# Reordering of the down-projection entries in the feed-forward phases, with the residual scratch homes adjusted to match

A Trainium2 kernel in Tile, reviewed for correctness before it was run.

## The reference

~~~python
import math
import jax, jax.numpy as jnp
from jax import lax
import numpy as np
D_MODEL = 1024
BATCH = 1
SEQ = 512
DEPTH = 2
N_MIXERS = 2
N_GLA_LAYERS = (DEPTH + 1) // 2
N_SB_LAYERS = DEPTH // 2
D_FF = 2816
EPS = 1e-6
GLA_HEADS = 4
GLA_DK = D_MODEL // 2
GLA_DV = D_MODEL
GLA_HK = GLA_DK // GLA_HEADS
GLA_HV = GLA_DV // GLA_HEADS
GLA_GATE_RANK = 16
GLA_GATE_TAU = 16.0
GLA_CHUNK = 64
GLA_IN_COLS = GLA_DK + GLA_DK + GLA_DV + GLA_DV + GLA_GATE_RANK
SB_HEADS = 16
SB_HD = D_MODEL // SB_HEADS
SB_QBLOCK = 128
SB_IN_COLS = 3 * D_MODEL
kernel_name = "hybrid_gla_stickbreaking_macaron"
def rmsnorm(x, g):
    xf = x.astype(jnp.float32)
    y = xf * lax.rsqrt(jnp.mean(xf * xf, axis=-1, keepdims=True) + EPS)
    return (y * g.astype(jnp.float32)).astype(x.dtype)
def swiglu(h, w_gate, w_up, w_down):
    return (jax.nn.silu(h @ w_gate) * (h @ w_up)) @ w_down
def gla_mixer(h, w_in, w_gk2, b_gk, o_norm, w_out):
    B, S, _ = h.shape
    nc = S // GLA_CHUNK
    proj = h @ w_in
    q, k, v, g, gk_lr = jnp.split(
        proj, [GLA_DK, 2 * GLA_DK, 2 * GLA_DK + GLA_DV, 2 * GLA_DK + 2 * GLA_DV], axis=-1)
    log_a = jax.nn.log_sigmoid((gk_lr @ w_gk2 + b_gk).astype(jnp.float32)) / GLA_GATE_TAU
    def to_chunks(t, d):
        return t.astype(jnp.float32).reshape(B, nc, GLA_CHUNK, GLA_HEADS, d).transpose(1, 0, 3, 2, 4)
    qc = to_chunks(q, GLA_HK) * (GLA_HK ** -0.5)
    kc = to_chunks(k, GLA_HK)
    vc = to_chunks(v, GLA_HV)
    bc = jnp.cumsum(to_chunks(log_a, GLA_HK), axis=3)
    causal = jnp.tril(jnp.ones((GLA_CHUNK, GLA_CHUNK), dtype=bool))
    def step(state, inp):
        q_t, k_t, v_t, b_t = inp
        o_inter = jnp.einsum('bhtk,bhkv->bhtv', q_t * jnp.exp(b_t), state)
        diff = b_t[:, :, :, None, :] - b_t[:, :, None, :, :]
        decay = jnp.exp(jnp.where(causal[:, :, None], diff, -jnp.inf))
        scores = jnp.einsum('bhtk,bhtsk,bhsk->bhts', q_t, decay, k_t)
        o_intra = jnp.einsum('bhts,bhsv->bhtv', scores, v_t)
        b_last = b_t[:, :, -1, :]
        k_dec = k_t * jnp.exp(b_last[:, :, None, :] - b_t)
        state = jnp.exp(b_last)[..., None] * state + jnp.einsum('bhsk,bhsv->bhkv', k_dec, v_t)
        return state, o_inter + o_intra
    state0 = jnp.zeros((B, GLA_HEADS, GLA_HK, GLA_HV), jnp.float32)
    _, o = lax.scan(step, state0, (qc, kc, vc, bc))
    o = o.transpose(1, 0, 3, 2, 4).reshape(B, S, GLA_HEADS, GLA_HV)
    o = rmsnorm(o, o_norm).reshape(B, S, GLA_DV)
    o = o.astype(h.dtype) * jax.nn.silu(g)
    return o @ w_out
def sb_mixer(h, w_in, w_out):
    B, S, _ = h.shape
    nb = S // SB_QBLOCK
    q, k, v = jnp.split(h @ w_in, 3, axis=-1)
    def heads(t):
        return t.reshape(B, S, SB_HEADS, SB_HD).transpose(0, 2, 1, 3)
    q, k, v = heads(q), heads(k), heads(v)
    q_blocks = q.reshape(B, SB_HEADS, nb, SB_QBLOCK, SB_HD).transpose(2, 0, 1, 3, 4)
    s_pos = jnp.arange(S)
    scale = 1.0 / math.sqrt(SB_HD)
    def block(args):
        idx, q_blk = args
        z = jnp.einsum('bhtd,bhsd->bhts', q_blk, k).astype(jnp.float32) * scale
        t_pos = idx * SB_QBLOCK + jnp.arange(SB_QBLOCK)
        mask = s_pos[None, :] < t_pos[:, None]
        sp = jnp.where(mask, jax.nn.softplus(z), 0.0)
        rem = lax.cumsum(sp, axis=3, reverse=True) - sp
        weights = jnp.where(mask, jnp.exp(jax.nn.log_sigmoid(z) - rem), 0.0)
        return jnp.einsum('bhts,bhsd->bhtd', weights.astype(v.dtype), v)
    o = lax.map(block, (jnp.arange(nb), q_blocks))
    o = o.transpose(1, 0, 3, 2, 4).reshape(B, S, D_MODEL)
    return o @ w_out
def setup_inputs(seed: int = 0) -> dict:
    key = jax.random.key(seed)
    ks = jax.random.split(key, 24)
    f32 = jnp.float32
    def nrm(k, shape, fan_in, gain=1.0):
        return jax.random.normal(k, shape, f32) * (gain * fan_in ** -0.5)
    def gain(k, shape):
        return 1.0 + 0.02 * jax.random.normal(k, shape, f32)
    return {
        "x": jax.random.normal(ks[0], (BATCH, SEQ, D_MODEL), f32),
        "ffn1_norm": gain(ks[1], (DEPTH, D_MODEL)),
        "ffn1_w_gate": nrm(ks[2], (DEPTH, D_MODEL, D_FF), D_MODEL),
        "ffn1_w_up": nrm(ks[3], (DEPTH, D_MODEL, D_FF), D_MODEL),
        "ffn1_w_down": nrm(ks[4], (DEPTH, D_FF, D_MODEL), D_FF),
        "mix_norm": gain(ks[5], (DEPTH, D_MODEL)),
        "ffn2_norm": gain(ks[6], (DEPTH, D_MODEL)),
        "ffn2_w_gate": nrm(ks[7], (DEPTH, D_MODEL, D_FF), D_MODEL),
        "ffn2_w_up": nrm(ks[8], (DEPTH, D_MODEL, D_FF), D_MODEL),
        "ffn2_w_down": nrm(ks[9], (DEPTH, D_FF, D_MODEL), D_FF),
        "gla_w_in": nrm(ks[10], (N_GLA_LAYERS, D_MODEL, GLA_IN_COLS), D_MODEL),
        "gla_w_gk2": nrm(ks[11], (N_GLA_LAYERS, GLA_GATE_RANK, GLA_DK), GLA_GATE_RANK),
        "gla_b_gk": 0.1 * jax.random.normal(ks[12], (N_GLA_LAYERS, GLA_DK), f32),
        "gla_o_norm": gain(ks[13], (N_GLA_LAYERS, GLA_HV)),
        "gla_w_out": nrm(ks[14], (N_GLA_LAYERS, GLA_DV, D_MODEL), GLA_DV),
        "sb_w_in": nrm(ks[15], (N_SB_LAYERS, D_MODEL, SB_IN_COLS), D_MODEL),
        "sb_w_out": nrm(ks[16], (N_SB_LAYERS, D_MODEL, D_MODEL), D_MODEL),
        "final_norm": gain(ks[17], (D_MODEL,)),
    }
def reference(x, ffn1_norm, ffn1_w_gate, ffn1_w_up, ffn1_w_down, mix_norm,
              ffn2_norm, ffn2_w_gate, ffn2_w_up, ffn2_w_down,
              gla_w_in, gla_w_gk2, gla_b_gk, gla_o_norm, gla_w_out,
              sb_w_in, sb_w_out, final_norm):
    for i in range(DEPTH):
        x = x + 0.5 * swiglu(rmsnorm(x, ffn1_norm[i]), ffn1_w_gate[i], ffn1_w_up[i], ffn1_w_down[i])
        h = rmsnorm(x, mix_norm[i])
        j = i // N_MIXERS
        if i % N_MIXERS == 0:
            y = gla_mixer(h, gla_w_in[j], gla_w_gk2[j], gla_b_gk[j], gla_o_norm[j], gla_w_out[j])
        else:
            y = sb_mixer(h, sb_w_in[j], sb_w_out[j])
        x = x + y.astype(x.dtype)
        x = x + 0.5 * swiglu(rmsnorm(x, ffn2_norm[i]), ffn2_w_gate[i], ffn2_w_up[i], ffn2_w_down[i])
    return rmsnorm(x, final_norm)
_drawn_inputs = setup_inputs
def setup_inputs(seed=0):
    import zlib
    import numpy as np
    out = dict(_drawn_inputs(seed))
    spreads = {}
    factors = {'ffn1_norm': 3.835, 'ffn2_norm': 5.783, 'gla_o_norm': 15.75, 'final_norm': 8.246}
    for name, (base, spread) in spreads.items():
        noise = np.random.default_rng([zlib.crc32(name.encode()), seed]).standard_normal(out[name].shape)
        drawn = base * np.exp(spread * noise) if base else spread * noise
        out[name] = __import__('jax').numpy.asarray(drawn.astype(out[name].dtype))
    for name, factor in factors.items():
        out[name] = (out[name] * factor).astype(out[name].dtype)
    return out
~~~

## The kernel before

This version passed the check below.

Parts that the change does not touch are left out, as marked.

~~~python
from contextlib import ExitStack
import numpy as np
import concourse.bass as bass
import concourse.tile as tile
from concourse import mybir
from concourse.masks import make_identity
from concourse._compat import with_exitstack
F32 = mybir.dt.float32
F32R = mybir.dt.float32r
BF16 = mybir.dt.bfloat16
U8 = mybir.dt.uint8
AF = mybir.ActivationFunctionType
ALU = mybir.AluOpType
PSUM = bass.MemoryType.PSUM
P = 128
T = 512
D = 1024
KD = D // P
FF = 2816
NT = T // P
EPS = 1e-6
LEVELS = (64, 32, 16, 8, 4, 2, 1)
NEG = -1.0e30
# ... lines 24 to 30 left out
def decoder(ctx: ExitStack, tc: tile.TileContext, a: dict, out: bass.AP):
    nc = tc.nc
    cp = ctx.enter_context(tc.tile_pool(name="cp", bufs=1))
    xp = ctx.enter_context(tc.tile_pool(name="xp", bufs=1))
    np_ = ctx.enter_context(tc.tile_pool(name="np", bufs=8))
    wp = ctx.enter_context(tc.tile_pool(name="wp", bufs=4))
    sp = ctx.enter_context(tc.tile_pool(name="sp", bufs=1))
    pp = ctx.enter_context(tc.tile_pool(name="pp", bufs=1, space=PSUM))
# ... lines 39 to 41 left out
    def psum(name, tag=None):
# ... lines 43 to 45 left out
        return pp.tile([P, T], F32, tag=tag, bufs=banks[tag], name=name)
    ident = cp.tile([P, P], F32, name="ident")
    make_identity(nc, ident)
    gT = cp.tile([P, 51], F32, name="gT")
    nc.vector.memset(gT[:, 50:51], 1.0)
    ones = gT[:, 50:51].to_broadcast([P, P])
    one_r = cp.tile([P, 16], F32R, name="one_r")[:, 0:1]
    ones_r = one_r.to_broadcast([P, P])
    xs = [xp.tile([P, T], F32, name=f"x{k}") for k in range(KD)]
    def mm(ps, l, r, first, last):
        st["pe"] = nc.tensor.matmul(ps, l, r, start=first, stop=last).ins
        recent.append(st["pe"])
    recent = []
    def mm3(ps, wh, wl, mh, ml, first, last):
        mm(ps, wh, turns(mh), first, False)
        mm(ps, wl, turns(mh), False, False)
        mm(ps, wh, turns(ml), False, last)
    class Chunk:
# ... lines 64 to 67 left out
        def load(self):
            if self.t is None:
                if self.pool is not None:
                    self.t = self.pool.tile([P, self.n, self.m], F32, tag="raw0", bufs=4, name="raw0")
                elif self.few:
                    self.t = st["few"].tile([P, self.n, self.m], F32, tag="rawd", bufs=2, name="rawd")
                else:
                    self.t = wp.tile([P, self.n, self.m], F32, tag="raw", bufs=2, name="raw")
                nc.sync.dma_start(self.t, self.src)
            return self.t
    def behind(ins):
        return tc.issue_after(ins) if ins is not None else ExitStack()
    class Entry:
        def __init__(self, units, body):
# ... lines 82 to 90 left out
        def split(self, after=None):
            if self.W is None:
                self.W = []
                for r, (_, _, n, m) in zip(self.view(), self.units):
                    self.W.append(self.parts(r, n, m, after or self.casts_behind))
        def parts(self, r, n, m, after):
            few = n * m < 1024
            if few:
                h, l = (
                    st["few"].tile([P, n * m], F32R, tag="v" + t, bufs=1, name="w" + t) for t in "hl"
                )
            else:
                h, l = (wp.tile([P, n * m], F32R, tag="w" + t, bufs=4, name="w" + t) for t in "hl")
            h, l = (t.rearrange("p (n m) -> p n m", m=m) for t in (h, l))
            pieces = r if isinstance(r, tuple) else (r,)
            for i, part in enumerate(pieces):
                k = slice(i * n // len(pieces), (i + 1) * n // len(pieces))
                with behind(after):
                    nc.scalar.copy(h[:, k], part)
                nc.vector.tensor_tensor(out=l[:, k], in0=part, in1=h[:, k].bitcast(F32), op=ALU.subtract)
            return h, l
    class Feed:
        def __init__(self):
            self.q, self.pos, self.cur = [], 0, None
        def start(self):
            i = self.pos
            self.pos += 1
            used, v = 0, self.q[i].v or {}
            for e in self.q[i : i + 3]:
                if not e.open or e.v is not None and "copied" not in e.v:
                    break
                used += sum(n * m >= 1024 for _, _, n, m in e.units)
# ... lines 123 to 135 left out
        def halves(self, n, end=None):
            while n > 0:
                if self.cur is None:
                    if self.pos == end:
# ... lines 140 to 145 left out
        def finish(self):
            if self.cur is not None:
                for _ in self.cur:
                    pass
                self.cur = None
        def entries(self, n, ordered=False):
            self.finish()
            for _ in range(n):
                body, more = self.start(), True
                while more:
                    with tc.issue_after(st["pe"]) if ordered else ExitStack():
                        more = next(body, self) is not self
    def ahead():
        return tc.high_priority(4000)
# ... lines 160 to 162 left out
    def feat(ch, f, evac, tag=None, defer=None):
        def body(W):
            (wh, wl), = W
            ps = psum("ps_f", tag)
            for part in (range(u, u + KD // 4) for u in range(0, KD, KD // 4)):
                for i in part:
                    k = st["made"][i]
                    mm3(ps, wh[:, k], wl[:, k], st["h"][k], st["l"][k], i == 0, i == KD - 1)
                if part[-1] == KD - 1:
                    if defer is None:
                        evac(ps)
# ... lines 174 to 178 left out
    def tok(w, c0, evac, tag=None):
# ... lines 180 to 201 left out
        )
    def back(w, r0, nf, hs, scale, nxt, late=0, tags=(None,) * 8):
        for dh in range(2):
            accs = []
# ... lines 206 to 212 left out
            def done(m, dh=dh, accs=accs):
# ... lines 214 to 217 left out
                )
                if nxt is not None:
                    nxt(k)
            def acc(m, dh=dh, accs=accs):
                if m == len(accs):
                    accs.append(psum("ps_b", tags[dh * 4 + m]))
                return accs[m]
            def prod(W, u, kk, m, f, acc=acc):
                wh, wl = W[u]
                s = slice(m * P, (m + 1) * P)
                mm3(acc(m), wh[:, kk, s], wl[:, kk, s], hs[f][0], hs[f][1], f == 0, f == nf - 1)
            if nf == KD and late:
                def body(W, prod=prod, done=done):
                    for ms in ((0, 1), (2, 3)):
# ... lines 232 to 259 left out
    def down(w, r0, nf, hs, part, nxt, late=0, homes=()):
        nd = KD // nf
        src = w[r0 : r0 + nf * P, part * nd * P : (part + 1) * nd * P]
        ch = Chunk(src.rearrange("(f p) c -> p f c", p=P), nf, nd * P)
        ch.few = True
        def body(W):
            (wh, wl), = W
            acc = []
            def prod(m, fs):
                if m == len(acc):
                    acc.append(psum("ps_d"))
                s = slice(m * P, (m + 1) * P)
                for f in fs:
                    mm3(acc[m], wh[:, f, s], wl[:, f, s], hs[f][0], hs[f][1], f == 0, f == nf - 1)
            if late:
                for m in range(nd):
                    prod(m, range(nf - late))
            for m in range(nd):
                prod(m, range(nf - late if late else 0, nf))
                ps = acc[m]
                k = part * nd + m
                if m < len(homes):
                    d = sp.tile([P, T], F32, tag=homes[m], name="d")
# ... lines 283 to 289 left out
                ).ins
                if nxt is not None:
                    nxt(k)
                yield
        feed.q.append(Entry([(ch, lambda t: t, nf, nd * P)], body))
    def seven_down(pool, w, r0, hs, part, nxt=None):
        H = T // 2
        lower, upper = (
            Chunk(w[r0 : r0 + 4 * P, c : c + 256].rearrange("(f p) c -> p f c", p=P), 4, 256)
            for c in (part * 256, 512 + part * 256)
        )
        lower.few = upper.few = True
# ... lines 302 to 305 left out
        def sums_12(_):
            a11, _, a21, a22 = halves()
            s = v["s12"] = pool().tile([P, 4, 256], F32, tag="s", bufs=4, name="s12")
# ... lines 309 to 311 left out
        def sums_34(_):
            a11, a12, a21, _ = halves()
            s = v["s34"] = pool().tile([P, 4, 256], F32, tag="s", bufs=4, name="s34")
# ... lines 315 to 317 left out
        def prod(ps, w, k0, m, b, first):
            for c in range(2):
                bh, bl = (turns(t) for t in hs[c][b])
                wh, wl = (t[:, k0 + c, m * P : (m + 1) * P] for t in w)
                for n, (l_, r_) in enumerate(((wh, bh), (wl, bh), (wh, bl))):
                    st["pe"] = nc.tensor.matmul(
                        ps, l_, r_, start=first and c + n == 0, stop=c == 1 and n == 2, skip_group_check=True
                    ).ins
        def add(m, up, col, ps):
            x = pair(xs[part * 2 + m + 4 * up][:, col * H : col * H + H])
            return nc.vector.scalar_tensor_tensor(out=x, in0=ps, scalar=0.5, in1=x, op0=ALU.mult, op1=ALU.add).ins
        def low_34(k0, added):
# ... lines 330 to 338 left out
        def body_1(W):
# ... lines 340 to 355 left out
            if v["second"].W is None:
                v["second"].view()
                v["second"].W = [tuple(wp.tile([P, 4, 256], F32R, tag="w" + t, bufs=4, name="w" + t) for t in "hl")]
# ... lines 359 to 371 left out
        def body_2(W):
            (s,) = W
            ws, qs = v["w"], v["q"]
            u3 = pool().tile([P, 2, H], F32, tag="c", bufs=1, name="u3")
# ... lines 376 to 382 left out
            for m in range(2):
                add(m, 0, 1, flat(qs[m]))
                if nxt is not None:
                    nxt(part * 2 + m)
            yield
            for m in range(2):
                prod(ws[m], v["a2"], 2, m, "t4", False)
                add(m, 1, 0, flat(ws[m]))
                if nxt is not None:
                    nxt(part * 2 + m + 4)
            yield
        units = [(lower, lambda t: halves()[0], 2, 256), (lower, sums_12, 4, 256), (lower, lambda t: halves()[1::2], 4, 256)]
# ... lines 395 to 398 left out
        feed.q[-1].v = v
    def back_tok(w, r0, nf, hs, done):
        units = []
        for dh in range(2):
# ... lines 403 to 406 left out
        def body(W):
            for i in range(NT):
                s = slice(i * P, (i + 1) * P)
                for dh in range(2):
                    cuts = (0, 256, 512) if (i, dh) == (NT - 1, 1) else (0, 512)
                    for c0, c1 in zip(cuts, cuts[1:]):
                        ps = psum("ps_bt")[:, 0 : c1 - c0]
                        c = slice(c0, c1)
                        for f in range(nf):
                            wh, wl = W[dh * (nf // 2) + f // 2]
                            hh, hl = hs[f]
                            mh, ml = turns(wh[:, f % 2, c]), turns(wl[:, f % 2, c])
                            mm(ps, hh[:, s], mh, f == 0, False)
# ... lines 420 to 425 left out
    def sumsq(k):
        if k == 0:
            st["ss"] = sp.tile([P, T], F32, tag="ss", name="ss")
            nc.scalar.activation(st["ss"], xs[k], AF.Square)
        else:
            sq = sp.tile([P, T], F32, tag="sq", name="sq")
            nc.scalar.activation(sq, xs[k], AF.Square)
            nc.vector.tensor_tensor(out=st["ss"], in0=st["ss"], in1=sq, op=ALU.add)
    def prep(k, gi):
# ... lines 435 to 437 left out
        h = np_.tile([P, T], F32R, tag="xh", name="xh")
        l = np_.tile([P, T], F32R, tag="xl", name="xl")
# ... lines 440 to 454 left out
    def rstd_1(sums, more):
        y = sp.tile([P, 1], F32, tag="ry", bufs=2, name="ry")
        nc.scalar.activation(y, sums, AF.Sqrt, bias=more)
        v = sp.tile([P, 1], F32, tag="rq", bufs=2, name="rv")
        nc.vector.tensor_tensor(out=v, in0=sums, in1=more, op=ALU.add)
        r = sp.tile([P, 1], F32, tag="r4", bufs=2, name="r1")
# ... lines 461 to 464 left out
    def rstd(sums, n):
        v = sp.tile([P, n], F32, tag="rv", bufs=2, name="rv")
        nc.vector.tensor_scalar(out=v, in0=sums, scalar1=1.0 / D, scalar2=EPS, op0=ALU.mult, op1=ALU.add)
        y = sp.tile([P, n], F32, tag="ry", bufs=2, name="ry")
        st["sqrt"] = nc.scalar.activation(y, v, AF.Sqrt).ins
        nc.vector.reciprocal(y, y)
        q = sp.tile([P, n], F32, tag="rq", bufs=2, name="rq")
# ... lines 472 to 474 left out
        r4 = sp.tile([P, n], F32, tag="r4", bufs=2, name="r4")
        nc.vector.tensor_tensor(out=r4, in0=y, in1=q, op=ALU.mult)
        return r4
    def stats_b(tag=None):
        ps = psum("ps_R", tag)
        dgs = sp.tile([P, T], F32, tag="ss", name="dg")
# ... lines 481 to 488 left out
        st["R"] = sp.tile([P, T], F32, tag="sq", name="R")
        nc.vector.tensor_copy(st["R"], ps)
    def sums_wide(pool, after):
        ss = st["ss"]
        h = sp.tile([P, T], F32R, tag="sq", name="sh")
        nc.scalar.copy(h, ss)
        l = pool.tile([P, T], F32R, tag="t", name="sl")
        nc.vector.tensor_tensor(out=l, in0=ss, in1=h.bitcast(F32), op=ALU.subtract)
        st["wide"] = ps = psum("ps_R")
        for r, ins, first in ((h, after[0], True), (l, after[1], False)):
            with tc.high_priority(100), tc.issue_after(ins):
                mm(ps, ones_r, turns(r), first, not first)
    def rstd_wide():
        ps = st["wide"]
        v = sp.tile([P, T], F32, tag="ss", name="v")
# ... lines 504 to 506 left out
        y = st["R"] = sp.tile([P, T], F32, tag="sq", name="R")
# ... lines 508 to 512 left out
    def two_halves(between=None):
        feed.finish()
        g = [feed.start(), feed.start()]
        for i in range(3):
            for n, x in enumerate(g):
                next(x, None)
                next(x, None)
                if between is not None and (i, n) == (1, 0):
                    between((recent[-4], recent[-1]))
    def new_norm():
# ... lines 523 to 530 left out
    def act(o, i, fn, **kw):
        with tc.issue_after(st["tab"]):
            st["last"] = nc.scalar.activation(o, i, fn, **kw).ins
    class FFN:
        GROUPS = ((0, 2), (2, 4), (4, 6), (6, 8), (8, 9), (9, 11))
        NORMED, SEVEN, AHEAD = 6, 2, 2
        DOWN_SEVEN = (1, 3, 5)
        SEVEN_UP = (2, 3, 4, 5, 6, 7, 8, 9, 10)
        HOMES = {0: ("d",), 2: ("d",), 4: ("d", "ss", "sq")}
        def __init__(self, wg, wu, wd, gi, nxt, first=False, last=False):
            self.gi, self.normed = gi, False
            self.down_seven = self.DOWN_SEVEN[: 2 if last else 3]
            self.after_ffn = bool(phases) and isinstance(phases[-1], FFN)
            self.defer, self.gates = [], []
            self.lead = []
            self.hs = [[] for _ in self.GROUPS]
            base, downs, late = len(feed.q), [], []
            self.sums_by, self.last_up = 10**6, None
            for group, (c0, c1) in enumerate(self.GROUPS):
                slots, put = 2 * (c1 - c0), 0
                if group == 1:
                    for put in range(self.AHEAD):
                        down(*downs[put][:6], late=put == 0, homes=homes)
                    put = self.AHEAD
                for i in range(slots):
                    c, f = c0 + i // 2, i % 2
                    if f == 0:
                        g, u = Chunk(cols(wg, c * 256, 256), KD, 256), Chunk(cols(wu, c * 256, 256), KD, 256)
                    d = self.defer if i == 0 and c == 0 else None
                    f_ = f
                    if first and c == 0:
                        g, u = (Chunk(cols(w, f * P, P), KD, P) for w in (wg, wu))
                        self.lead += [g, u]
                        f_ = 0
                    if c >= self.SEVEN:
                        if f == 0:
                            self.sums_by = min(self.sums_by, len(feed.q) - base)
                            self.seven(g)
                            if c == self.SEVEN:
                                self.opens = feed.q[-2:]
                                for e in self.opens:
                                    e.open = False
                    elif c not in self.SEVEN_UP:
                        feat(g, f_, self.evac_g, defer=d)
                    elif f == 0:
                        feat(g, 0, self.evac_g), feat(g, 1, self.evac_g)
                        self.sums_by = min(self.sums_by, len(feed.q) - base)
                    if c not in self.SEVEN_UP:
                        feat(u, f_, lambda ps, h=group: self.evac_u(ps, h), defer=d)
                    elif f == 1:
                        self.seven(u, group)
                    if late and i == late[0][0]:
                        seven_down(*late.pop()[1])
                    while c >= self.SEVEN and put < len(downs) * (i + 1) // slots:
                        down(*downs[put])
                        put += 1
                    if group - 1 in self.down_seven and i == 1:
                        args = (lambda: self.tp, wd, self.GROUPS[group - 1][0] * 256, self.hs[group - 1])
                        seven_down(*args, 0)
                        late.append((1 if last and slots == 2 else 0, (*args, 1)))
                for x in downs[put:]:
                    down(*x)
                n = 2 * (c1 - c0)
                end = group + 1 == len(self.GROUPS)
                homes = self.HOMES.get(group, ())
                downs = [
                    (
                        wd,
                        c0 * 256,
                        n,
                        self.hs[group],
                        part,
                        nxt if end else None,
                        0,
                        () if last and group == 4 and part else homes,
                    )
                    for part in range(n)
                ]
                if group in self.down_seven:
                    downs = []
            self.count = len(feed.q) - base
            if last:
                back_tok(wd, c0 * 256, n, self.hs[group], nxt)
            else:
                for part in range(2):
                    seven_down(lambda: self.tp, wd, c0 * 256, self.hs[group], part, nxt)
            self.total = len(feed.q) - base
        def seven(self, ch, group=None):
            H = T // 2
            s12, v = [None], {}
            def sums_12(t):
                s = s12[0] = self.tp.tile([P, KD, P], F32, tag="s", bufs=4, name="s12")
                nc.vector.tensor_tensor(out=s[:, 0:4], in0=t[:, 0:4, P:], in1=t[:, 4:8, P:], op=ALU.add)
                nc.vector.tensor_tensor(out=s[:, 4:8], in0=s[:, 0:4], in1=t[:, 0:4, 0:P], op=ALU.subtract)
                return s
            def sums_34(t):
                s = self.tp.tile([P, KD, P], F32, tag="s", bufs=4, name="s34")
                nc.vector.tensor_tensor(out=s[:, 0:4], in0=t[:, 0:4, 0:P], in1=t[:, 0:4, P:], op=ALU.subtract)
                nc.vector.tensor_tensor(out=s[:, 4:8], in0=t[:, 4:8, 0:P], in1=s12[0][:, 4:8], op=ALU.subtract)
                return s
            def prod(o, w, w0, b, first=True, c0=0):
                for j in range(4):
                    bh, bl = (turns(t) for t in b(j))
                    wh, wl = (t[:, w0 + j, c0 : c0 + P] for t in w)
                    for n, (l_, r_) in enumerate(((wh, bh), (wl, bh), (wh, bl))):
                        st["pe"] = nc.tensor.matmul(
                            o, l_, r_, start=first and j + n == 0, stop=j == 3 and n == 2, skip_group_check=True
                        ).ins
            def half(k0, c):
# ... lines 640 to 648 left out
            def body_1(W):
# ... lines 650 to 654 left out
                o0, o1 = v["o"] = [self.tp.tile([P, T], F32, tag="t", name=n) for n in ("o0", "o1")]
# ... lines 656 to 672 left out
            def body_2(W):
# ... lines 674 to 677 left out
                u3 = self.tp.tile([P, H], F32, tag="c", bufs=1, name="u3")
# ... lines 679 to 684 left out
                with ahead():
                    nc.vector.tensor_tensor(out=oh, in0=flat(q), in1=oh, op=ALU.add)
                    gate(o0, H, oh)
                if group is not None:
                    close_0(o0)
                with ahead():
# ... lines 691 to 693 left out
                with ahead():
                    gate(o1, 0, flat(w))
                if group is not None:
                    close_1(o0, o1)
                    del self.gates[:2]
# ... lines 699 to 701 left out
            def close_0(o0):
                if group in self.down_seven:
                    self.close_first(o0, group)
                else:
                    self.close(o0, group)
            def close_1(o0, o1):
                if group in self.down_seven:
                    self.close_second(o0, o1, group)
                else:
# ... lines 711 to 720 left out
        def scaled(self, k):
            t = self.tp.tile([P, T], F32, tag="t", name="xn")
# ... lines 723 to 731 left out
        def normed_input(self):
            self.n, self.ts = [None] * KD, [None] * KD
            H = T // 2
            def sub(o, p, q):
                nc.vector.tensor_tensor(out=o, in0=p, in1=q, op=ALU.subtract)
            def piece(j):
                x, y = self.scaled(j), self.scaled(j + 4)
                for k, t in ((j, x), (j + 4, y)):
                    h = self.hp.tile([P, T], F32R, tag="nh", bufs=8, name="nh")
                    l = self.hp.tile([P, T], F32R, tag="nl", bufs=8, name="nl")
                    self.n[k] = self.cut(h, l, t)
                ts = self.tp.tile([P, 4, H], F32, tag="s", bufs=4, name="ts")
# ... lines 744 to 749 left out
        def sums(self):
            def piece(i):
                h = np_.tile([P, T], F32R, tag="xh", name="th")
                l = np_.tile([P, T], F32R, tag="xl", name="tl")
                self.ts[i] = self.cut(h, l, self.ts[i].rearrange("p a b -> p (a b)"))
            return [lambda i=i: piece(i) for i in (0, 1, 2, 4, 6, 3, 5, 7)]
        def evac_g(self, ps):
            t = self.tp.tile([P, T], F32, tag="t", name="t")
            if not self.normed:
                nc.vector.tensor_tensor(out=pair(t), in0=flat(ps), in1=pair(st["R"]), op=ALU.mult)
            st["silu"] = nc.scalar.activation(pair(t), flat(ps) if self.normed else pair(t), AF.Silu).ins
            self.gates.append(t)
        def evac_u(self, ps, group):
            t = self.tp.tile([P, T], F32, tag="t", name="t")
            if not self.normed:
                nc.vector.tensor_tensor(out=pair(t), in0=flat(ps), in1=pair(st["R"]), op=ALU.mult)
            with ahead():
# ... lines 767 to 769 left out
                self.close(t, group)
            if group == 0 and len(self.hs[0]) == 4:
                self.last_up = updated
                for e in self.opens:
                    e.open, e.sums_behind, e.casts_behind = True, updated, st["closed"]
        def close(self, t, group):
            h = self.hp.tile([P, T], F32R, tag="hh", name="hh")
            l = self.hp.tile([P, T], F32R, tag="hl", name="hl")
            self.hs[group].append(self.cut(h, l, t))
        def close_first(self, o0, group):
            n, H = len(self.hs[group]), T // 2
            h, l = (self.n[n][i][:, H:T] for i in range(2))
            self.hs[group].append({"b11": self.cut(h, l, o0[:, 0:H])})
        def close_second(self, o0, o1, group):
            b, H = self.hs[group][-1], T // 2
            ts = self.tp.tile([P, 4, H], F32, tag="s", bufs=4, name="ts")
            def sub(i, p, q):
# ... lines 787 to 791 left out
            def two():
                return (self.hp.tile([P, T], F32R, tag=t, name=t) for t in ("hh", "hl"))
# ... lines 794 to 796 left out
            b["t1"], b["t2"] = (h[:, 0:H], l[:, 0:H]), (h[:, H:T], l[:, H:T])
            if group + 1 == len(self.GROUPS) and len(self.hs[group]) == 2:
                h, l = self.cut(*self.n[4], ts[:, 2:4].rearrange("p a b -> p (a b)"))
                b["t3"], b["t4"] = (h[:, 0:H], l[:, 0:H]), (h[:, H:T], l[:, H:T])
            elif len(self.hs[group]) == 1:
                for i in (2, 3):
                    h, l = (t[:, H:T] for t in self.n[i])
                    b[f"t{i + 1}"] = self.cut(h, l, ts[:, i])
            else:
                h = sp.tile([P, T], F32R, tag="sq", name="t34")
                l = sp.tile([P, T], F32R, tag="ss", name="t34")
                self.cut(h, l, ts[:, 2:4].rearrange("p a b -> p (a b)"))
                b["t3"], b["t4"] = (h[:, 0:H], l[:, 0:H]), (h[:, H:T], l[:, H:T])
        def run(self, between=None):
            with tc.tile_pool(name="hp", bufs=8, reuse_waits="tile") as self.hp, tc.tile_pool(
                name="tp", bufs=5, reuse_waits="tile"
            ) as self.tp:
                st["few"] = self.hp
                new_norm()
                if st["ss"] is not None:
                    if self.after_ffn:
                        tables(st["closed"])
                    elif "sigm" in st:
                        tables(st["sigm"])
                    two_halves(lambda after: sums_wide(self.tp, after))
                    rstd_wide()
                flush(self.defer)
                def spread(todo, n):
                    for i in range(n):
                        for piece in todo[i * len(todo) // n : (i + 1) * len(todo) // n]:
                            with behind(self.last_up):
                                piece()
# ... lines 829 to 838 left out
                feed.entries(self.count - self.sums_by - 1, True)
                if between is not None:
                    with tc.issue_after(st["closed"]):
                        nc.scalar.preload_act_table_set("sqrt_and_others")
                    feed.q[feed.pos].split()
                    between(self.tp)
                feed.entries(self.total - self.count)
                if len(self.down_seven) > 2:
                    st["order"] = (0, 1, 4, 5, 2, 3, 6, 7)
    class GLA:
        def __init__(self, w_in, w_gk2, b_gk, og, w_out, nxt):
            self.w_in, self.w_gk2, self.b_gk, self.og = w_in, w_gk2, b_gk, og
            self.defer = []
            self.q, self.k, self.b, self.v = [None] * 4, [None] * 4, [None] * 4, []
            self.gn, self.on, self.hs = [None] * KD, [None] * KD, []
            chunks = [Chunk(cols(w_in, c * 256, 256), KD, 256) for c in range(4)]
            def qk(h):
# ... lines 856 to 861 left out
            for c in range(4):
                ch = Chunk(cols(w_in, 2048 + c * 256, 256), KD, 256)
                for f in range(2):
                    feat(ch, f, lambda ps, j=2 * c + f: self.evac_g(j, ps), "a")
            back(w_out, 0, KD, self.hs, 1.0, nxt, late=2, tags=("a", "a", "z", "z", "z", "t", "t", "o"))
        def page(self, name):
            return self.qp.tile([P, T], F32, tag="q", name=name)
# ... lines 869 to 885 left out
        def evac_g(self, j, ps):
            self.gn[j] = self.gp.tile([P, T], F32, tag="g", name="gn")
            nc.vector.tensor_tensor(out=pair(self.gn[j]), in0=flat(ps), in1=pair(st["R"]), op=ALU.mult)
            s = self.ep.tile([P, T], F32, tag="s", bufs=2, name="sg")
# ... lines 890 to 898 left out
        def gate_weights(self):
            gr = self.ep.tile([P, KD, 16], F32, tag="gr", bufs=1, name="gr")
            with nc.allow_non_contiguous_dma("gate columns"):
                nc.gpsimd.dma_start(gr, cols(self.w_in, 3072, 16))
            self.gs = gs = self.ep.tile([P, KD, P], F32R, tag="gs", bufs=1, name="gs")
# ... lines 904 to 908 left out
            w2 = self.gp.tile([P, T], F32, tag="g", name="w2")
# ... lines 910 to 914 left out
            self.w2 = self.gp.tile([P, T], F32R, tag="g", name="w2r")
# ... lines 916 to 918 left out
            one = self.ep.tile([P, 64], F32R, tag="one", bufs=1, name="one")[:, 0:1]
            nc.scalar.copy(one, gT[:, 50:51])
            self.ones = one.to_broadcast([P, P])
            self.tri = self.ep.tile([P, P], F32, tag="tri", bufs=1, name="tri")
            nc.gpsimd.dma_start(self.tri, a["c_tri"])
            lf = self.ep.tile([P, len(LEVELS) * P // 2], F32, tag="e", bufs=8, name="lf")
            nc.gpsimd.dma_start(lf, a["c_lvl"])
            self.lvl = self.ep.tile([P, len(LEVELS) * P // 2], U8, tag="lvl", bufs=1, name="lvl")
            nc.vector.tensor_copy(self.lvl, lf)
            self.ga = self.gp.tile([P, T], F32R, tag="g", name="ga")
# ... lines 929 to 934 left out
        def gate_logits(self):
            ga, t = self.ga, self.ep.tile([P, T], F32, tag="e", bufs=8, name="gl")
# ... lines 937 to 943 left out
            for i in range(NT):
                ps = psum("ps_z", "z")
                mm(ps, ga[:, i * P : (i + 1) * P], turns(self.w2), True, True)
                t = self.gp.tile([P, T], F32, tag="g", name="la")
# ... lines 948 to 960 left out
        def levels(self, h):
            q, k, b = self.q[h], self.k[h], self.b[h]
            H = P // 2
            self.S[h] = S = self.hp.tile([P, NT, P], F32, tag="S", bufs=3, name="S")
            def prepare(B):
# ... lines 966 to 968 left out
                e = self.ep.tile([P, T], F32, tag="e", bufs=8, name="e")
# ... lines 970 to 987 left out
            def pick(ps, li):
                B = LEVELS[li]
# ... lines 990 to 1026 left out
        def output(self, h):
# ... lines 1028 to 1031 left out
            kd = ep.tile([P, T], F32, tag="e", bufs=8, name="kd")
# ... lines 1033 to 1040 left out
            eb = hp.tile([P, T], F32, tag="eb", name="eb")
            act(eb, b, AF.Exp)
            el = hp.tile([P, NT], F32, tag="el", name="el")
# ... lines 1044 to 1051 left out
            kt = hp.tile([P, n3], F32, tag="kt", name="kt")
# ... lines 1053 to 1067 left out
            for i, o in enumerate(os):
                s = hp.tile([P, 256], F32, tag="st", bufs=6, name="st")
# ... lines 1070 to 1088 left out
            sq, t = (ep.tile([P, T], F32, tag="e", bufs=8, name="osq") for _ in range(2))
# ... lines 1090 to 1093 left out
            sh = ep.tile([P, T], F32R, tag="e", bufs=8, name="sh")
            sl = ep.tile([P, T], F32R, tag="e", bufs=8, name="sl")
# ... lines 1096 to 1101 left out
            vv = ep.tile([P, T], F32, tag="e", bufs=8, name="vv")
# ... lines 1103 to 1105 left out
            y = ep.tile([P, T], F32, tag="y", bufs=2, name="y")
            act(y, vv, AF.Ln)
            act(y, y, AF.Exp, scale=-0.5)
            y2 = ep.tile([P, T], F32, tag="y", bufs=2, name="y2")
# ... lines 1110 to 1121 left out
        def close(self, h):
            for j in (2 * h, 2 * h + 1):
                nc.vector.tensor_tensor(out=self.on[j], in0=self.on[j], in1=self.gn[j], op=ALU.mult)
                hh = self.gp.tile([P, T], F32R, tag="g", name="oh")
                hl = self.qp.tile([P, T], F32R, tag="q", name="ol")
                nc.scalar.copy(hh, self.on[j])
                nc.vector.tensor_tensor(out=hl, in0=self.on[j], in1=hh.bitcast(F32), op=ALU.subtract)
                self.hs.append((hh, hl))
        def step(self, n=1):
            feed.step(n, self.end)
            self.close_ready()
        def close_ready(self):
            while self.closed < min(self.outs, self.gates // 2):
                self.close(self.closed)
                self.closed += 1
        def run(self):
            with ExitStack() as es:
                self.qp = es.enter_context(tc.tile_pool(name="qp", bufs=12, reuse_waits="tile"))
                self.gp = es.enter_context(tc.tile_pool(name="gp", bufs=8, reuse_waits="tile"))
                vp = es.enter_context(tc.tile_pool(name="vp", bufs=1, reuse_waits="tile"))
                self.hp = es.enter_context(tc.tile_pool(name="hp2", bufs=2, reuse_waits="tile"))
                self.ep = es.enter_context(tc.tile_pool(name="ep", bufs=6, reuse_waits="tile"))
                self.v = [vp.tile([P, D], F32, name=f"v{i}") for i in range(NT)]
# ... lines 1145 to 1187 left out
    class SB:
        BK = {3: (0, 0), 2: (1, 0), 1: (2, 0), 0: (2, 256)}
        WID = (512, 384, 384)
        TW = (512, 512, 256)
        def __init__(self, w_in, w_out, nxt):
            self.defer, self.qk, self.hs = [], {}, []
            def pair(p):
# ... lines 1195 to 1207 left out
        def evac_q(self, p, ps):
            t = self.qp.tile([P, T], F32, tag="n", bufs=2, name="n")
# ... lines 1210 to 1212 left out
            def parts(cast):
                for e in range(2):
                    own, oth = slice(e * 64, e * 64 + 64), slice(64 - e * 64, 128 - e * 64)
                    m = self.qp.tile([P, T], F32R, tag="mq", name="mq")
# ... lines 1217 to 1222 left out
        def evac_k(self, p, ps):
            t = self.qp.tile([P, T], F32, tag="n", bufs=2, name="n")
# ... lines 1225 to 1230 left out
            def parts(cast):
                for e in range(2):
                    own, oth = slice(e * 64, e * 64 + 64), slice(64 - e * 64, 128 - e * 64)
                    m = self.qp.tile([P, T], F32R, tag="kh", name="kh")
                    l = self.qp.tile([P, T], F32R, tag="kl", name="kl")
# ... lines 1236 to 1243 left out
        def parts(self, after=None):
# ... lines 1245 to 1247 left out
            while self.later:
                self.later.pop(0)(cast)
        def logits(self, o_, l_, r_, first, last=False):
            nc.tensor.matmul(o_, l_, r_, start=first, stop=last, skip_group_check=True)
        def weights_log(self, p, e):
# ... lines 1253 to 1283 left out
        def weights(self, p, e):
            ys = self.ys.pop((p, e))
            self.wt[p, e] = wt = []
            for bk, blocks in ((0, (0,)), (1, (1, 3)), (2, (2,))):
# ... lines 1288 to 1295 left out
                t = self.hp.tile([P, w], F32, tag=f"w{bk}", name="wt")
# ... lines 1297 to 1299 left out
        def values(self, p):
# ... lines 1301 to 1313 left out
            h = self.op.tile([P, T], F32R, tag="oh", name="oh")
            l = self.op.tile([P, T], F32R, tag="ol", name="ol")
# ... lines 1316 to 1318 left out
        def run(self):
            with ExitStack() as es:
                vp = es.enter_context(tc.tile_pool(name="vp2", bufs=1, reuse_waits="tile"))
                self.op = es.enter_context(tc.tile_pool(name="op", bufs=8, reuse_waits="tile"))
                self.qp = es.enter_context(tc.tile_pool(name="qp2", bufs=4, reuse_waits="tile"))
                self.hp = es.enter_context(tc.tile_pool(name="hp3", bufs=2, reuse_waits="tile"))
                self.v = [vp.tile([P, D], F32, name=f"w{i}") for i in range(NT)]
                self.ys, self.wt = {}, {}
                self.later, self.hold = [], False
                self.own = vp.tile([P, T], F32, name="own")
                nc.gpsimd.memset(self.own[:, 0 : T - P], 0.0)
                nc.vector.tensor_copy(self.own[:, T - P : T], ident)
                self.l = [vp.tile([P, w], F32, name=f"l{bk}") for bk, w in enumerate(self.WID)]
                self.r = []
                for bk, w in enumerate(self.WID):
                    self.r.append([vp.tile([P, w], F32, name=f"r{bk}{e}") for e in range(2)])
# ... lines 1335 to 1373 left out
    phases = []
    def ffn(n, i, gi, nxt, **kw):
        phases.append(FFN(a[f"ffn{n}_w_gate"][i], a[f"ffn{n}_w_up"][i], a[f"ffn{n}_w_down"][i], gi, nxt, **kw))
    xt = {}
    def to_tokens(tp):
        st["tp"] = tp
        fin = st["fin"] = tp.tile([P, D], F32, tag="s", bufs=4, name="fin")
# ... lines 1381 to 1396 left out
    def last(dh, i, ps, c0, c1):
# ... lines 1398 to 1404 left out
        if end:
            junk = sp.tile([P, T], F32, tag="ss", name="junk")
# ... lines 1407 to 1411 left out
        if dh == 0:
            st["xf"] = st["tp"].tile([P, T], F32, tag="s", bufs=4, name="xf")
            nc.vector.tensor_tensor(out=st["xf"], in0=x, in1=fin[:, 0:T], op=ALU.mult)
            st["sum"] = sp.tile([P, 1], F32, tag="rv", bufs=2, name="sum")
# ... lines 1416 to 1438 left out
    def begin(ip):
        pin = tc.keep_in_program_order
        gls = [ip.tile([r, P], F32, name=f"gl{n}") for n, r in enumerate((16, 34))]
# ... lines 1442 to 1450 left out
        x0 = ip.tile([P, 4, NT, 256], F32, name="x0")
        entries = {"g": feed.q[0], "u": feed.q[1], "q": feed.q[2]}
        raw = {}
        for nm, c in zip("guqr", phases[0].lead):
            c.pool = ip
            raw[nm] = c.t = ip.tile([P, KD, P], F32, tag="raw0", bufs=4, name="raw0")
# ... lines 1457 to 1467 left out
        W = {}
        for nm, e in entries.items():
            W[nm] = tuple(
                wp.tile([P, KD * P], F32R, tag="w" + t, bufs=4, name="w" + t).rearrange("p (n m) -> p n m", m=P)
# ... lines 1472 to 1474 left out
        nh, nl = (
            [np_.tile([P, T], F32R, tag="x" + t, name="x" + t) for _ in range(KD)] for t in "hl"
        )
        st["nh"], st["nl"], st["ss"] = nh, nl, None
        sums = [ip.tile([P, NT], F32, name=f"sums{n}") for n in range(4)]
        n4 = lambda tag: sp.tile([P, NT], F32, tag=tag, bufs=2, name=tag)
        v, y, q, r4 = n4("rv"), n4("ry"), n4("rq"), n4("r4")
        dgs = sp.tile([P, T], F32, tag="ss", name="dg")
        st["r4"], st["R"] = r4, sp.tile([P, T], F32, tag="sq", name="R")
# ... lines 1484 to 1518 left out
        def square(o, scalar):
# ... lines 1520 to 1522 left out
            junk = ip.tile([P, T], F32, tag="j" if scalar else "jv", bufs=2, name="junk")
# ... lines 1524 to 1642 left out
    with tc.tile_pool(name="ip", bufs=1) as ip:
# ... lines 1644 to 1648 left out
_INS = [
# ... lines 1650 to 1662 left out
def kernel(**inputs):
# ... lines 1664 to 1669 left out
    for name, v in host.items():
        arrays[f"in_{name}_dram"] = v
        args[name] = nc.dram_tensor(
            f"in_{name}_dram", v.shape, mybir.dt.from_np(v.dtype), kind="ExternalInput"
        ).ap()
    out = nc.dram_tensor("out_0_dram", (1, T, D), F32, kind="ExternalOutput").ap()
# ... lines 1676 to 1680 left out
~~~

## The change

The change rearranges the queue of down-projection work in the feed-forward phases that are not the last. The first seven-product down projection of group 3 moves between the gate and the up projection of the single-chunk group 4. The two plain down projections of group 4 are held back and alternated with the two seven-product down projections of group 5, so that residual updates, norm preparation and matmuls overlap at the end of the phase. The scratch homes of group 4's second part shrink to `d`, because `ss` and `sq` are already in use for the next norm's sum of squares by then.

~~~diff
--- before.py
+++ after.py
@@ -580,15 +580,20 @@
                     elif f == 1:
                         self.seven(u, group)
                     if late and i == late[0][0]:
                         seven_down(*late.pop()[1])
-                    while c >= self.SEVEN and put < len(downs) * (i + 1) // slots:
+                    while c >= self.SEVEN and put < len(downs) * (i + 1) // slots and group not in self.down_seven[2:]:
                         down(*downs[put])
                         put += 1
-                    if group - 1 in self.down_seven and i == 1:
+                    if group - 1 in self.down_seven and i == (1 if last or slots > 2 else 0):
                         args = (lambda: self.tp, wd, self.GROUPS[group - 1][0] * 256, self.hs[group - 1])
                         seven_down(*args, 0)
                         late.append((1 if last and slots == 2 else 0, (*args, 1)))
+                if group in self.down_seven[2:]:
+                    for part in range(2):
+                        down(*downs[part])
+                        seven_down(lambda: self.tp, wd, c0 * 256, self.hs[group], part, nxt)
+                    put = 2
                 for x in downs[put:]:
                     down(*x)
                 n = 2 * (c1 - c0)
                 end = group + 1 == len(self.GROUPS)
@@ -601,20 +606,17 @@
                         self.hs[group],
                         part,
                         nxt if end else None,
                         0,
-                        () if last and group == 4 and part else homes,
+                        homes[: 1 - last] if group == 4 and part else homes,
                     )
                     for part in range(n)
                 ]
                 if group in self.down_seven:
                     downs = []
             self.count = len(feed.q) - base
             if last:
                 back_tok(wd, c0 * 256, n, self.hs[group], nxt)
-            else:
-                for part in range(2):
-                    seven_down(lambda: self.tp, wd, c0 * 256, self.hs[group], part, nxt)
             self.total = len(feed.q) - base
         def seven(self, ch, group=None):
             H = T // 2
             s12, v = [None], {}
~~~

## The check

The check is the build for the chip, then a run in the instruction-level simulator with its race detector on. The run must end, and the outputs must be finite and agree with the reference within bounds. The ways it can end:

A. it passes
B. a data race: two accesses to the same memory (SBUF, PSUM or DRAM) that nothing orders, a PSUM bank conflict among them
C. a semaphore race: a wait that different increments can meet, or an increment or clear that is not ordered with a wait and can change what the wait sees
D. deadlock or hang: instructions wait on each other for ever, whether the build finds the cycle, the simulator stops, or the run times out
E. NaN or inf turns up in an output or on the way
F. wrong values: finite, but they differ from the reference by more than the check allows
G. a read of memory that was never written or still holds another tile's data, or an access out of bounds
H. the build refuses the kernel: no space, an operand or instruction that the hardware rules do not allow, or a check of the builder such as low-precision accumulation
I. the chip stops the program with an error

## The review, before the run

The last phase comes first, since it should be unchanged. There `down_seven` is `(1, 3)`, so `self.down_seven[2:]` is empty and the new block never runs. `i == (1 if last or slots > 2 else 0)` is still 1, and `homes[: 1 - last]` is `homes[:0]`, the old `()`. The other three FFN phases have `down_seven[2:] == (5,)`, so everything below concerns them.

**Queue order.** The old tail was: u9, down(4,0), g10, u10, down(4,1), seven_down(5,0), seven_down(5,1). The new tail is: u9, g10, u10, down(4,0), seven_down(5,0), down(4,1), seven_down(5,1). `Feed.start` advances `self.pos` by one, so bodies are traced in that order.

**Who writes `xs[k]`, and when `nxt(k)` reads it.** This place deserves the least trust.
- Group 4 has `n = 2`, so `nd = KD // nf` is 4 and `k = part * nd + m`. Part 0 updates x0..x3 and part 1 updates x4..x7.
- `seven_down` splits differently. `add` updates `xs[part * 2 + m + 4 * up]`, so part 0 covers x0, x1, x4, x5 and part 1 covers x2, x3, x6, x7.
- `seven_down(5,0)` ends with `nxt(part * 2 + m)` and `nxt(part * 2 + m + 4)`, which are nxt(0), nxt(1), nxt(4) and nxt(5).
- In the new order, down(4,1) adds to x4 and x5 after nxt(4) and nxt(5). Its own `nxt` is None, because `nxt if end else None` is false for group 4. Nothing prepares those tiles again.

The visible parts of the norm path are eager. `sumsq` squares `xs[k]` and creates `st["ss"]` at k == 0, and `prep` allocates the `xh`/`xl` tiles. The new `homes[:1]` itself assumes that `ss` and `sq` are live by down(4,1).

Tile keeps traced order between these accesses. The Square and the split therefore read x4 and x5 without group 4's contribution, and the later add waits for them. That is a correctly ordered read of a stale value, not a race.

**Size of the error.** Group 4 is 256 of 2816 hidden rows, 1/11 of the FFN output. With a norm gain near 3.8, half the FFN output has a standard deviation of roughly 5, so the missing share is about 1.5 against an x of about 5. That is about 30% error on two of eight feature tiles entering the next norm, plus a wrong sum of squares. It happens after three phases and feeds GLA, the second layer's first FFN and the stick-breaking mixer. No rounding bound covers it. The residual itself ends complete; only the normalised inputs are wrong.

**Checked and found safe.**
- `late`: group 4 appends `(0, ...)` at i == 0 after the test. At i == 1 the test fails, and group 5 pops it at i == 0, so each part is queued once.
- `put = 2` with two downs leaves `downs[put:]` empty, so no down is doubled or lost.
- `count` now equals `total`, so the final `feed.entries(0)` only finishes the current entry. The group 5 seven_downs move into the ordered run, whose `tc.issue_after(st["pe"])` edges point backwards and make no cycle.
- `sp` homes: group 3's `t34` in `sq`/`ss` is last read in seven_down(3,1), before down(4,0) uses those tags. down(4,1) uses only `d`, so it does not wait on the live `ss`.
- Gate tiles: seven_down(3,0) between g8 and u8 holds two `t` tiles, the same shape as seven_down(3,1) between g9 and u9 before.
- `hh`/`hl`: group 4's two pairs live longer, beside group 5's. Counting two pairs per seven-product chunk gives about 6 of 8 slots.
- seven_down followed by a plain down already occurred in group 3 at i == 0, so weight lookahead meets no new pairing there.
- PSUM: the plain down takes its accumulators one at a time when `late` is 0; start and stop flags are unchanged.
- Shapes, dtypes and pool sizes are untouched. Nothing new is read unwritten, and finite inputs stay finite.

Chances: A 3%, B 1%, C 0.5%, D 2.5%, E 0.5%, F 91%, G 0.5%, H 0.5%, I 0.5%.

Forecast: F

## The result

The version gave wrong values.

~~~text
output 0 (1, 512, 1024): relative error 3.941e-01 (under 2e-2 is asked for); farthest at (0, 73, 496): 15.802062034606934 for -2.9146618843078613
~~~

## Why

The fault is the order in which the new block queues four entries in the FFN phases that are not the last:

`for part in range(2):`
`down(*downs[part])`
`seven_down(lambda: self.tp, wd, c0 * 256, self.hs[group], part, nxt)`

The block runs with group 5, while `downs` still holds group 4's parts. The queue becomes down(4,0), seven_down(5,0), down(4,1), seven_down(5,1).

The two helpers cut the eight residual tiles differently. Group 4 covers one chunk, so `n` is 2 and `nd = KD // nf` is 4. With `k = part * nd + m`, down(4,0) adds to x0..x3 and down(4,1) adds to x4..x7. `seven_down` adds to `xs[part * 2 + m + 4 * up]`, so its part 0 covers x0, x1, x4, x5 and its part 1 covers x2, x3, x6, x7.

`seven_down` also announces its tiles as finished. Part 0 calls `nxt(part * 2 + m)` and `nxt(part * 2 + m + 4)`, which are nxt(0), nxt(1), nxt(4) and nxt(5). At that moment x4 and x5 still lack group 4's contribution, which down(4,1) adds only afterwards. Group 4's parts carry `nxt if end else None`, which is None, so nothing prepares x4 and x5 again. The tiles x6 and x7 are safe, because nxt(6) and nxt(7) come from seven_down(5,1), after down(4,1).

`sumsq` squares `xs[k]` when it is called. The norm step therefore takes two of the eight feature tiles from an unfinished residual. Group 4 is 256 of 2816 hidden rows. In the first phase its share of the half-scaled FFN output is, by estimate, about 1.5 against an x of about 5, roughly 30% on those tiles. This can happen in three phases, and every later layer builds on the result. A relative error of 3.941e-01 against a bound of 2e-2 is of that order.

No race is reported, because the accesses are ordered as traced: the read comes first and the add second. The values stay finite: the stale tiles hold ordinary written values.

Before the change, down(4,0) and down(4,1) were both queued while group 5's own gates and ups were being queued. Both seven_downs followed after the loop, so every `nxt` came after the last add to its tile.

No repair is shown. The smallest one the evidence supports keeps the delay and gives up the alternation (not run):

`for part in range(2):`
`    down(*downs[part])`
`for part in range(2):`
`    seven_down(lambda: self.tp, wd, c0 * 256, self.hs[group], part, nxt)`

This cures the cause, since all additions to a tile then precede its `nxt`. Swapping down and seven_down inside the loop would not help: then nxt(0), nxt(1), nxt(4) and nxt(5) would precede both group 4 parts.

Other lines of the change do not cause the fault. The extra `while` condition only delays group 4's parts. The `i == (1 if last or slots > 2 else 0)` test moves seven_down(3,0). The `homes[: 1 - last]` edit only keeps `ss` and `sq` free of down(4,1). Removing the `else` branch moves the seven_downs, which now count toward `self.count` and so are traced in the ordered run.

The evidence does not settle everything. The definitions of `nxt` and most of `prep` are left out, so whether every non-last phase suffers equally is open. An FFN that follows an FFN might read `xs` again in `scaled`. The run gives only a final error, with no intermediate values and no run of a repaired queue.

## On a chip

By the code, a chip would produce the same kind of wrong output: the early norm read and the late addition are in the traced program order, so correct synchronisation preserves the mistake. This rests on the kernel's code; no chip run is shown.

## The review in hindsight

The review was right on cause and letter. The deciding step was listing which tiles each helper writes and comparing that with the `nxt` calls: "In the new order, down(4,1) adds to x4 and x5 after nxt(4) and nxt(5)." It then checked that group 4's own `nxt` is None, which ruled out a later preparation. It also separated ordering from meaning by calling this "a correctly ordered read of a stale value, not a race", which is the reason for F and not B.

The size estimate of about 30% used only the first phase's norm gain, but it was enough to rule out an error lost in rounding. One claim rests on code that is left out: that the fault feeds GLA, the second layer's first FFN and the stick-breaking mixer. The `nxt` definitions are not printed, so this is inferred for all three, and how much of an FFN that follows an FFN uses the early split is open.

## What to carry to other kernels

When accumulation steps into shared tiles are reordered or interleaved, write out which tile indices each step updates and at which step each tile is announced as finished. Equal part numbers do not mean equal tiles: here one helper cut eight tiles into halves and the other into pairs from both halves. A scheduler that keeps traced order will faithfully preserve a read that is traced too early, so a clean race report says nothing about whether the value was complete.
